# A change to a kernel

A Trainium2 kernel in raw Bass. Each change is traced through the code before it is run; then its result is given, and at the end why.

## The inputs

From the reference program:

~~~python
D_MODEL = 1024
BATCH = 1
SEQ = 256
DEPTH = 2
DEC_BATCH = 8
DEC_SEQ = 1
PAST_LEN = 2048
PAGE_SIZE = 128
N_MIXERS = 2
N_LRU_LAYERS = (DEPTH + 1) // 2
N_MLSTM_LAYERS = DEPTH // 2
CONV_W = 4
D_RNN = D_MODEL
LRU_BLOCKS = 16
LRU_BW = D_RNN // LRU_BLOCKS
LRU_C = 8.0
M_INNER = 2 * D_MODEL
M_HEADS = 4
M_HD = M_INNER // M_HEADS
QKV_BS = 4
M_CHUNK = 64
N_KEYS = 128
N_EXPERTS = N_KEYS * N_KEYS
P_HEADS = 8
P_DKEY = 256
P_HALF = P_DKEY // 2
P_TOPK = 16
PEER_BLOCK = 256
EPS = 1e-6
kernel_name = 'hybrid_rglru_mlstm_peer_adaln_step'
~~~

The reference program's inputs, by name, type and shape:

~~~text
x_prompt: float32 [1, 256, 1024]
x_sample: float32 [8, 1, 1024]
c_prompt: float32 [1, 1024]
c_sample: float32 [8, 1024]
state_lru_h: float32 [1, 8, 1024]
state_lru_conv: float32 [1, 8, 3, 1024]
state_mlstm_C: float32 [1, 8, 4, 512, 512]
state_mlstm_n: float32 [1, 8, 4, 512]
state_mlstm_m: float32 [1, 8, 4]
state_mlstm_conv: float32 [1, 8, 3, 2048]
w_ada: float32 [2, 1024, 6144]
b_ada: float32 [2, 6144]
norm_mix: float32 [2, 1024]
norm_ffn: float32 [2, 1024]
norm_f: float32 [1024]
lru_w_in: float32 [1, 1024, 2048]
lru_conv_w: float32 [1, 4, 1024]
lru_conv_b: float32 [1, 1024]
lru_w_a: float32 [1, 16, 64, 64]
lru_b_a: float32 [1, 1024]
lru_w_i: float32 [1, 16, 64, 64]
lru_b_i: float32 [1, 1024]
lru_lambda: float32 [1, 1024]
lru_w_out: float32 [1, 1024, 1024]
ml_w_in: float32 [1, 1024, 4096]
ml_conv_w: float32 [1, 4, 2048]
ml_conv_b: float32 [1, 2048]
ml_w_q: float32 [1, 512, 4, 4]
ml_w_k: float32 [1, 512, 4, 4]
ml_w_v: float32 [1, 512, 4, 4]
ml_w_ig: float32 [1, 6144, 4]
ml_b_ig: float32 [1, 4]
ml_w_fg: float32 [1, 6144, 4]
ml_b_fg: float32 [1, 4]
ml_skip: float32 [1, 2048]
ml_ln_g: float32 [1, 2048]
ml_w_out: float32 [1, 2048, 1024]
peer_w_q: float32 [2, 1024, 2048]
peer_keys: float32 [2, 8, 2, 128, 128]
peer_u: float32 [2, 16384, 1024]
peer_v: float32 [2, 16384, 1024]
~~~

## The kernel

This version passes the check below. Parts that the changes do not touch are left out, as marked.

~~~python
from contextlib import ExitStack
import concourse.bass as bass
from concourse import mybir
ALU = mybir.AluOpType
ACT = mybir.ActivationFunctionType
F32 = mybir.dt.float32
F32R = mybir.dt.float32r
U32 = mybir.dt.uint32
AX_X = mybir.AxisListType.X
P = 128
TILE = 1024
SLOTS = 8
HALVES = 4
PAIRS = SLOTS // 2
# ... lines 15 to 21 left out
def column_layout(D, D_RNN, M_INNER):
    at, out = 0, {}
# ... lines 24 to 32 left out
def tile_plan(D, D_RNN, M_INNER, DEPTH, N_KEYS):
    kd, kr, km = D // P, D_RNN // P, M_INNER // P
    at, first = 0, {}
# ... lines 36 to 39 left out
        first[name] = at
        at += n
    return first, at
def half_plan(D, D_RNN, M_INNER, N_KEYS):
    kd, kr, km = D // P, D_RNN // P, M_INNER // P
    at, first = 0, {}
# ... lines 46 to 48 left out
        first[name] = at
# ... lines 50 to 52 left out
def decoder_step(nc, stream, cols_d, consts_d, c_d, x_d, lru_h_d, lru_conv_d, ml_conv_d, ml_n_d, gates_d, C_d,
# ... lines 54 to 56 left out
    NSMP = lru_conv_d.shape[3]
    NPR = TOK - NSMP
    KM = ml_conv_d.shape[1]
    D, M_INNER = NC * P, KM * P
    HEADS = 4
    HC = KM // HEADS
    MHD = M_INNER // HEADS
    NSEQ = NSMP + 1
    KEYS = P
# ... lines 66 to 68 left out
    FIRST, NTILES = tile_plan(D, D, M_INNER, 2, KEYS)
    HALF = half_plan(D, D, M_INNER, KEYS)
# ... lines 71 to 73 left out
    with ExitStack() as ctx:
        def sb(name, shape, dt=F32):
            return ctx.enter_context(nc.sbuf_tensor(name, shape, dt))
        def sem(name):
            return ctx.enter_context(nc.semaphore(name))
# ... lines 79 to 104 left out
        w_hi, w_lo = w_parts[:, 0], w_parts[:, 1]
        g_hi, g_lo = g_parts[:, 0], g_parts[:, 1]
        ps = ctx.enter_context(nc.psum_tensor("ps", [P, 8, BANK], F32))
# ... lines 108 to 117 left out
        def scr(at, *shape):
            n = 1
            for s in shape:
                n *= s
            assert at + n <= 6144
            v = SCR[:, at:at + n]
            names = "abcd"[:len(shape)]
            if len(shape) == 1:
                return v
            return v.rearrange(f"p ({' '.join(names)}) -> p {' '.join(names)}", **dict(zip(names[1:], shape[1:])))
        def col(name, i=0, n=1):
            return cols[:, COL[name][0] + i:COL[name][0] + i + n]
# ... lines 130 to 132 left out
        scale = scr(512, NC, NSEQ)
# ... lines 134 to 143 left out
        MT = KM * TOK
        xm = big(0, KM, 3 + NPR)
        xms = big(KM * (3 + NPR), KM, 4, NSMP)
        MB = KM * (3 + NPR) + KM * 4 * NSMP
        xc, qT, kT, vT = (big(MB + i * MT, KM, TOK) for i in range(4))
        hT = vT
# ... lines 150 to 152 left out
        Cbuf = [big(MB + (1 + i // 4) * MT + i % 4 * 2 * MHD, 2, MHD) for i in range(8)]
        CBUFS = len(Cbuf)
        UNITS = 2 * NSMP * HEADS
        RB = VB + 4 * M_INNER
        assert RB == V_AT
        Cq = big(RB, MHD)
        v_raw = hT.rearrange("p c t -> p (c t)")
        GB = RB + M_INNER
# ... lines 161 to 173 left out
        qn = big(GB, KM, NSMP)
        qs = big(GB + 128, KM, NSMP)
        one_col = big(GB + 256, 2 * HEADS * NSMP - 1)
        em = big(0, HEADS, NPR)
# ... lines 178 to 185 stand in the diff
        mu_s = big(MT + KM * NSMP, HEADS, NSMP)
        std_s = big(MT + KM * NSMP + HEADS * NSMP, HEADS, NSMP)
        exp_f, zero, Frow, t_a, t_b, t_c = (scr(i * TOK, TOK) for i in range(6))
        G = big(0, KEYS, TOK)
# ... lines 190 to 202 left out
        ssum = scr(1944, NB, PH)
        EXP_ROWS, FREE_ROW = (40, 72, (TB + 16 * TOK + 2 * 2048) // TOK // 8 * 8), TC // TOK // 8 * 8
        picks = scr(0, NB, 3, PICKS)
        pickT = scr(1152, 3, TOK)
        minus_w = scr(0, TOK)
        OH = 4
        BY_ACT = 3
        oh_j = [scr(2048 + i * 1024, 4, KEYS) for i in range(OH)]
        oh_i = [scr(2048 + i * 1024 + 512, 4, KEYS) for i in range(OH)]
        pair_in = [sem(f"pair_in{i}") for i in range(PAIRS)]
        pairs_used = sem("pairs_used")
# ... lines 214 to 257 left out
        st_done = sem("st_done")
# ... lines 259 to 262 left out
        den_done = sem("den_done")
        num_done = sem("num_done")
        num_read = sem("num_read")
# ... lines 266 to 272 stand in the diff
        C_in = [sem(f"C_in{i}") for i in range(CBUFS)]
        C_out = [sem(f"C_out{i}") for i in range(CBUFS)]
        vb_done = sem("vb_done")
# ... lines 276 to 279 left out
        one_col_ready = sem("one_col_ready")
        qs_ready = sem("qs_ready")
        C_scaled = sem("C_scaled")
# ... lines 283 to 288 stand in the diff
        Cq_turned = sem("Cq_turned")
        hT_ready = sem("hT_ready")
        mu_done = sem("mu_done")
# ... lines 292 to 296 left out
        z_ready = sem("z_ready")
# ... lines 298 to 315 left out
        hi_ready = sem("hi_ready")
        lo_ready = [sem("lo_even_ready"), sem("lo_odd_ready")]
# ... lines 318 to 325 left out
        def u_tile_at(l, row):
            if mixed(l, row):
                k = 2 * (row - MIXED[0])
                return FIRST["u0_ada1"] + k, HALF["u0_ada1"] + 2 * k
            name, k = ("u0_end", row - MIXED[1]) if l == 0 and row >= MIXED[1] else (f"u{l}", row)
            return FIRST[name] + k, HALF[name] + 2 * k
        def half_of(n, half):
# ... lines 333 to 340 stand in the diff
        npr_ready = sem("npr_ready")
        block = ctx.enter_context(nc.Block())
        GROUPS = TOK // 4
# ... lines 344 to 346 left out
        def _(sp):
            def pair(n, slot):
                sp.dma_start(ring[:, 2 * slot:2 * slot + 2, :].rearrange("p a b -> p (a b)"),
# ... lines 350 to 363 stand in the diff
                pe.wait_ge(pair_in[(n0 + k) // 2 % PAIRS], (r + (n0 + k) // SLOTS + 1) * 16)
            def w_at(n0, k, c):
                return ring[:, (n0 + k) % SLOTS, c * P:(c + 1) * P]
            def begins(ins, n0, k):
                if (n0 + k) % 2 == 0:
                    ins.then_inc(pairs_used, 1)
            def mm(out, lhsT, rhs, start=True, stop=True, shared=False):
                return nc.tensor.matmul(out, lhsT, rhs, start=start, stop=stop, skip_group_check=shared)
            def split_chunk(out, n, j0, rounds=0, start=True, stop=True, v_row=None, norm=None):
                for half in range(2):
                    j = j0 + half
                    pe.wait_ge(lo_ready[half], rounds * SLOTS + (j // 2 + 1))
                    for i in range(4):
                        c = 4 * half + i
                        w = (w_hi[:, j % HALVES, i * P:(i + 1) * P], w_lo[:, j % HALVES, i * P:(i + 1) * P])
                        if v_row is None:
                            x_hi, x_lo = h_hi[:, c, :], h_lo[:, c, :]
                            first, end = start and c == 0, stop and c == NC - 1
                        else:
                            x_hi, x_lo = g_hi[:, v_row % 2, :], g_lo[:, v_row % 2, :]
                            out, first, end = ps[:, c, 0:TOK], start, stop
                        if norm is not None:
                            pe.wait_ge(h_ready, norm * NC + c + 1)
                        last = mm(out, w[0], x_hi, first, False)
# ... lines 388 to 411 left out
            def ada_tile(n, c, j0, rounds=0):
                for half in range(2):
                    j = j0 + half
                    pe.wait_ge(lo_ready[half], rounds * SLOTS + (j // 2 + 1))
# ... lines 416 to 436 left out
            for k in range(2 * NC):
# ... lines 438 to 441 left out
                if k > 0 and 2 * k % NC == 0:
                    part = 1 + 2 * k // NC
# ... lines 444 to 465 left out
            def peer(l):
# ... lines 467 to 489 left out
                def u_rows(r, first_row):
                    for k in range(SLOTS):
# ... lines 492 to 496 left out
                        rounds = r * 2 if mix else r
# ... lines 498 to 562 left out
            for j in range(3):
                need(n0, 2 * j)
                for c in range(KM):
# ... lines 566 to 570 left out
                    if j == 2 or c == 0:
                        first = mm(ps[:, 4 + n % 4, NPR:TOK], w, tokens(j, c, NPR, TOK))
# ... lines 573 to 612 left out
            last.then_inc(st_done, 1)
# ... lines 614 to 647 left out
            for hd in range(HEADS):
                for c in range(HC):
                    last = mm(ps[:, 7, P + hd * NSMP:P + (hd + 1) * NSMP], ones, qn[:, hd * HC + c, :],
                              c == 0, c == HC - 1)
# ... lines 652 to 656 left out
            def prompt_C(n):
                hd = n // HC
                if n >= 2:
                    pe.wait_ge(cp_copied, n - 1)
                for t in range(2):
                    mm(ps[:, 7, NPR + n:NPR + n + 1], kt[:, t, n * P:(n + 1) * P], ones[:, 0:1], t == 0, t == 1)
                for t in range(2):
                    last = mm(ps[:, 5 + n % 2, :], kt[:, t, n * P:(n + 1) * P],
                              vt[:, t, hd * MHD:(hd + 1) * MHD], t == 0, t == 1)
                last.then_inc(cp_done, 1)
            def spread_v(m):
                b, hd = m // HEADS, m % HEADS
                if m >= 2:
                    pe.wait_ge(C_new, 2 * (m - 2) + 2)
                mm(ps[:, m % 2, :], v_pick[:, b:b + 1].to_broadcast([2 * NSMP, P]),
                   v_stack[:, hd * MHD:(hd + 1) * MHD]).then_inc(vb_done, 1)
# ... lines 673 to 680 stand in the diff
                    o = ps[:, 2 + i, hd % 2 * NPR:(hd % 2 + 1) * NPR]
                    for c in range(HC):
                        last = mm(o, ones, src[:, hd * HC + c, 0:NPR], c == 0, c == HC - 1)
                last.then_inc(ready, 1)
            n0 = FIRST["ml_z"]
            spread_v(0)
            for m in range(NSMP * HEADS):
                if m + 1 < NSMP * HEADS:
                    spread_v(m + 1)
                if m < KM:
                    if m >= 2:
                        pe.wait_ge(z_ready, m - 1)
                    split_chunk(ps[:, 2 + m % 2, 0:TOK], n0 + m, HALF["ml_z"] + 2 * m)
# ... lines 694 to 697 left out
                for i in range(2):
                    if m == AT_MU + i:
                        pe.wait_ge(z_ready, KM)
                        head_sums(i, hT, mu_done)
                    if m == AT_VAR + i:
# ... lines 703 to 706 left out
            for e in range(HC):
# ... lines 708 to 710 left out
            last.then_inc(Cq_turned, 1)
            pe.wait_ge(hT_ready, 1)
            mm(ps[:, 2, 0:KM * NSMP], ones, hT[:, :, NPR:TOK]).then_inc(mu_done, 1)
# ... lines 714 to 719 stand in the diff
        @block.scalar
        def _(act):
            def flat(v):
                return v.rearrange("p c t -> p (c t)")
            def func(to, of, f, **kw_):
                return nc.scalar.activation(to, of, f, **kw_)
            def high(n, j0, rounds=0):
                act.wait_ge(pair_in[n // 2 % PAIRS], (rounds + n // SLOTS + 1) * 16)
                for half in range(2):
                    j = j0 + half
                    if j >= HALVES or not isinstance(rounds, int):
                        act.wait_ge(half_used, rounds * (2 * SLOTS) + (j - HALVES + 1))
                    func(w_hi[:, j % HALVES, :], half_of(n, half), ACT.Copy).then_inc(hi_ready, 1)
            def tile_used(j0, rounds=0):
                act.wait_ge(half_used, rounds * (2 * SLOTS) + (j0 + 2))
            act.dma_start(c_sb, c_d).then_inc(cond_in, 16)
            for to, of in ((cols[:], cols_d), (consts[:], consts_d), (x[:], x_d), (h0, lru_h_d)):
                act.dma_start(to, of).then_inc(inputs_in, 16)
# ... lines 738 to 740 left out
            func(c_parts[:, :, 0:NSEQ], c_sb, ACT.Copy).then_inc(c_hi_ready, 1)
            for t in range(NC):
                high(t, HALF["ada0"] + 2 * t)
            act.wait_ge(inputs_in, 16 * 5)
            def norm(n, stage=None):
# ... lines 746 to 754 left out
                if stage:
                    act.wait_ge(h_made, n * (NC + 1) + 1)
                    func(h_hi[:, :, NPR:TOK], h_raw[n][:, :, NPR:TOK], ACT.Copy).then_inc(h_hi_ready, 1)
# ... lines 758 to 767 left out
            func(lam8[:], col("lru_lambda", 0, NC), ACT.Abs).then_inc(lam_abs, 1)
            act.wait_ge(lam_abs, 1)
            func(lam8[:], lam8[:], ACT.Exp, scale=-1.0).then_inc(lam_exp, 1)
            norm(0, "lru_in")
            n0, j0 = FIRST["lru_in"], HALF["lru_in"]
# ... lines 773 to 782 left out
            for g, (to, bias) in enumerate(((ra, "lru_b_a"), (ig, "lru_b_i"))):
                for c in range(NC):
                    n = g * NC + c
                    act.wait_ge(lgate_done, n + 1)
                    func(to[:, c, :], ps[:, n % 6, 0:TOK], ACT.Sigmoid, bias=col(bias, c)).then_inc(lgate_act, 1)
            act.wait_ge(loga_ready, 1)
            for hf in HALVES_OF_NC:
                func(flat(ra[:, hf, :]), flat(la[:, hf, :]), ACT.Exp).then_inc(a_ready, 1)
            for i, hf in enumerate(HALVES_OF_NC):
                act.wait_ge(a_ready, i + 1)
                func(flat(la[:, hf, :]), flat(la[:, hf, :]), ACT.Tanh, scale=-1.0).then_inc(a_ready, 1)
            for i, hf in enumerate(HALVES_OF_NC):
                act.wait_ge(tt_ready, i + 1)
                func(flat(la[:, hf, :]), flat(la[:, hf, :]), ACT.Sqrt).then_inc(sqrt_ready, 1)
            def peer(l):
# ... lines 798 to 805 stand in the diff
                for k in range(2 * PH):
                    if k + 2 < 2 * PH:
                        high(n0 + k + 2, j0 + 2 * k + 4)
                    tile_used(j0 + 2 * k)
                    func(pq[:, k, :], ps[:, k % 4, 0:TOK], ACT.Copy).then_inc(pq_ready[l], 1)
                n = 0
                for b, (t0, nb) in enumerate(BLOCKS):
                    for q in range(4):
                        act.wait_ge(sc_done[l], n + 1)
                        func(flat(S[0:nb, b, 4 * q:4 * q + 4, :]), ps[0:nb, 4 + n % 4, :], ACT.Copy)\
# ... lines 816 to 824 left out
                def rows(r, first_row):
                    for row in range(first_row, first_row + SLOTS):
                        mix = mixed(l, row)
                        rounds = r * 2 if mix else r
                        for i in range(2 if mix else 1):
                            ahead = tile_of[row] + i + 2
                            if ahead < len(order):
# ... lines 832 to 838 left out
                at = 0
                for until in sorted({*EXP_ROWS, *MIXED, FREE_ROW, KEYS}):
# ... lines 841 to 846 left out
                    at = until
# ... lines 848 to 891 left out
            for k in range(KM + 2):
                if k + 2 < KM:
                    high(n0 + k + 2, j0 + 2 * k + 4)
                if k < KM:
                    tile_used(j0 + 2 * k)
                    last_tap(xc, xm, xms, k, KM, k % 4, "ml_conv_w", "ml_conv_b").then_inc(mx_copied, 1)
                if k >= 2:
                    act.wait_ge(conv_ready, k - 1)
                    func(xc[:, k - 2, :], xc[:, k - 2, :], ACT.Silu).then_inc(xc_ready, 1)
            n = 0
            for j, to in enumerate((qT, kT, vT)):
                for c in range(KM):
                    act.wait_ge(qkv_done, n + 1)
                    func(to[:, c, :], ps[:, 4 + n % 4, 0:TOK], ACT.Copy,
                         scale=float(MHD) ** -0.5 if j == 1 else 1.0).then_inc(qkv_act, 1)
# ... lines 907 to 910 left out
            func(exp_f[0:HEADS], exp_f[0:HEADS], ACT.Exp, scale=-1.0).then_inc(gate_exp, 1)
            n = 0
            for to, factor, nblocks in ((kt, float(MHD) ** -0.5, 2), (vt, 1.0, 3)):
                for b in range(nblocks):
                    nb = BLOCKS[b][1]
                    for q in range(KM // 4):
# ... lines 917 to 920 left out
                        else:
                            o = slice(q * BANK, (q + 1) * BANK)
                            func(v_stack[:, o], ps[0:2 * NSMP, n % 4, :], ACT.Copy,
                                 scale=col("v_sign")[0:2 * NSMP]).then_inc(v_signed, 1)
                            func(v_raw[0:2 * NSMP, o], ps[0:2 * NSMP, n % 4, :], ACT.Copy).then_inc(vk_copied, 1)
# ... lines 926 to 928 left out
            for i in range(2):
                last = func(flat(em[:, 2 * i:2 * i + 2, :]), ps[:, 6 + i, :], ACT.Exp, scale=-1.0)
            last.then_inc(em_ready, 1)
            act.wait_ge(rows_ready, 1)
            func(flat(srow[0:HEADS]), flat(srow[0:HEADS]), ACT.Exp).then_inc(srow_exp, 1)
# ... lines 934 to 941 left out
            n0, j0 = FIRST["ml_z"], HALF["ml_z"]
            for k in range(2):
                high(n0 + k, j0 + 2 * k)
            def scale_C(m):
                b, hd = m // HEADS, m % HEADS
                for q in range(2):
                    u = 2 * m + q
                    act.wait_ge(C_in[u % CBUFS], 16 * (u // CBUFS + 1))
                    C_u = flat(Cbuf[u % CBUFS])
                    func(C_u, C_u, ACT.Copy, scale=bc[:, hd, 0, b:b + 1]).then_inc(C_scaled, 1)
# ... lines 952 to 960 stand in the diff
                    k = m - 1
                    if k + 2 < KM:
                        high(n0 + k + 2, j0 + 2 * k + 4)
                    tile_used(j0 + 2 * k)
                    func(z[:, k, :], ps[:, 2 + k % 2, 0:TOK], ACT.Silu).then_inc(z_ready, 1)
                if m + 1 < NSMP * HEADS:
                    scale_C(m + 1)
                scale_rd(m)
# ... lines 969 to 979 stand in the diff
                        func(hsq[:, 8 * i:8 * i + 8, :], hT[:, 8 * i:8 * i + 8, 0:NPR], ACT.Square)\
                            .then_inc(hsq_ready, 1)
                    if m == AT_SQRT + i:
                        act.wait_ge(hvar_ready, i + 1)
                        func(flat(hstd[:, 2 * i:2 * i + 2]), flat(hstd[:, 2 * i:2 * i + 2]), ACT.Sqrt)\
                            .then_inc(hstd_ready, 1)
            act.wait_ge(hvar_ready, 3)
            func(flat(std_s), flat(std_s), ACT.Sqrt).then_inc(hstd_ready, 1)
            peer(1)
            norm(4)
        @block.gpsimd
        def _(pool):
            def joined(v):
# ... lines 993 to 1002 stand in the diff
                with pool.Fori(0, POOL_ROWS // SLOTS) as r:
                    for k in range(SLOTS):
                        j = j0 + 2 * k + 1
                        pool.wait_ge(hi_ready, r * (2 * SLOTS) + (j + 1))
                        nc.gpsimd.tensor_tensor(w_lo[:, j % HALVES, :], half_of(FIRST[f"u{l}"] + k, 1),
                                                w_hi[:, j % HALVES, :].bitcast(F32), ALU.subtract)\
                            .then_inc(lo_ready[1], 1)
            def differences(l):
                iota3 = iota.unsqueeze(1).to_broadcast([P, BY_ACT, KEYS])
                def build(r, s):
                    if not (isinstance(r, int) and r == 0):
                        pool.wait_ge(route_done[l], r * OH + (s + 1 - OH))
                    i3 = pickT[:, 0, bass.ds(r * (4 * OH) + 4 * s, BY_ACT)].unsqueeze(2)\
                        .to_broadcast([P, BY_ACT, KEYS])
                    nc.gpsimd.tensor_tensor(oh_i[s][:, 0:BY_ACT, :], iota3, i3, ALU.subtract)\
# ... lines 1018 to 1021 left out
                with pool.Fori(1, GROUPS // OH) as r:
# ... lines 1023 to 1034 left out
            pool.dma_start(nst, ml_n_d).then_inc(ml_inputs_in, 16)
            pool.dma_start(joined(xms[:, :, 0:3, :]), joined(ml_conv_d)).then_inc(ml_inputs_in, 16)
            pool.wait_ge(conv_ready, KM)
            pool.dma_start(ml_conv_p_o, xm[:, :, NPR:NPR + 3]).then_inc(ml_conv_stored, 16)
# ... lines 1039 to 1063 stand in the diff
            differences(1)
            pool.wait_ge(y_ready, 1)
# ... lines 1066 to 1073 stand in the diff
        def _(dve):
            count = [0]
            def link(ins):
                count[0] += 1
                ins.then_inc(dve_seq, 1)
                dve.wait_ge(dve_seq, count[0])
            vec = nc.vector
            tt, ts, stt = vec.tensor_tensor, vec.tensor_scalar, vec.scalar_tensor_tensor
            def flat(v):
                return v.rearrange("p c t -> p (c t)")
            def low(n, j0, r=0, halves=2):
                for half in range(halves):
                    j = j0 + half
                    dve.wait_ge(hi_ready, r * (2 * SLOTS) + (j + 1))
                    tt(w_lo[:, j % HALVES, :], half_of(n, half), w_hi[:, j % HALVES, :].bitcast(F32),
                       ALU.subtract).then_inc(lo_ready[half], 1)
            def tile_used(j0):
                dve.wait_ge(half_used, j0 + 2)
            def copy_part(l, j0):
                tile_used(j0)
                for half in range(2):
                    vec.tensor_copy(ada_rows[l][half][0:2 * NSEQ, :], ps[0:2 * NSEQ, 4 + half, :])\
                        .then_inc(ada_copied, 1)
            def minus_softplus(out, raw, e, z_, z2, p, scale_):
                link(ts(z_, e, 2.0, None, ALU.add))
                link(vec.reciprocal(z_, z_))
# ... lines 1100 to 1111 left out
            def norm(n, gain, l, part, stage):
# ... lines 1113 to 1118 left out
                ts(rstd, ps[:, 0, 0:TOK], 1.0 / D, EPS, ALU.mult, ALU.add).then_inc(ms_ready, 1)
                dve.wait_ge(rms_ready, n + 1)
                link(vec.reciprocal(rstd, rstd))
                hs_ = h[:, :, NPR:TOK]
                link(tt(hs_, x[:, :, NPR:TOK], rstd[:, NPR:TOK].unsqueeze(1).to_broadcast([P, NC, NSMP]), ALU.mult))
                link(tt(hs_, hs_, scale[:, :, 1:NSEQ], ALU.mult))
                tt(hs_, hs_, shift[:, :, 1:NSEQ], ALU.add).then_inc(h_made, 1)
                for c in range(NC + 2):
# ... lines 1127 to 1132 left out
                    if c >= 2:
                        dve.wait_ge(h_hi_ready, n * (NC + 1) + c)
                        stt(h_lo[:, c - 2, 0:NPR], h[:, c - 2, 0:NPR], shift[:, c - 2, 0:1],
                            h_hi[:, c - 2, 0:NPR].bitcast(F32), ALU.add, ALU.subtract).then_inc(h_ready, 1)
# ... lines 1137 to 1168 left out
            def modulation(l, first, n, seen):
                tt(mod[l][:, first:first + n, :],
                   ps[:, 7, first * NSEQ:(first + n) * NSEQ].rearrange("p (c s) -> p c s", s=NSEQ),
                   over_tokens(col(f"b_ada{l}", first, n), NSEQ), ALU.add).then_inc(mod_ready, 1)
# ... lines 1173 to 1198 left out
            for i, hf in enumerate(HALVES_OF_NC):
                dve.wait_ge(a_ready, i + 3)
                link(tt(bx[:, hf, :], ra[:, hf, :], ra[:, hf, :], ALU.mult))
                stt(la[:, hf, :], bx[:, hf, :], 1.0, la[:, hf, :], ALU.add, ALU.mult).then_inc(tt_ready, 1)
# ... lines 1203 to 1218 left out
            def peer(l):
# ... lines 1220 to 1223 left out
                def low_row():
                    row = rows[0]
                    if row < KEYS:
                        n, j = u_tile_at(l, row)
                        if row == POOL_ROWS:
                            dve.wait_ge(lo_ready[1], j // 2)
# ... lines 1230 to 1237 left out
                for b, (t0, nb) in enumerate(BLOCKS):
# ... lines 1239 to 1276 left out
                    tt(picks[0:nb, b, 2, :].rearrange("p (a k) -> p a k", a=PH), tp,
                       tp[:, :, 0:1].to_broadcast([nb, PH, TOPK]), ALU.subtract).then_inc(top_ready[l], 1)
# ... lines 1279 to 1339 left out
                def v_rows(r):
                    for k in range(SLOTS):
                        low(FIRST[f"v{l}"] + k, HALF[f"v{l}"] + 2 * k, r)
                        dve.wait_ge(g_hi_ready[l], r * SLOTS + (k + 1))
                        tt(g_lo[:, k % 2, :], BIG[:, bass.ds(r * (SLOTS * TOK) + k * TOK, TOK)],
                           g_hi[:, k % 2, :].bitcast(F32), ALU.subtract).then_inc(g_lo_ready[l], 1)
# ... lines 1346 to 1352 left out
            for k in range(1, KM + 1):
# ... lines 1354 to 1358 left out
                tap(xc, xm, xms, k - 1, KM, "ml_conv_w", 2).then_inc(conv_ready, 1)
            vec.tensor_copy(xm_twice.rearrange("p c (r b) -> p c r b", r=2),
                            xms[:, :, 3, :].unsqueeze(2).to_broadcast([P, KM, 2, NSMP])).then_inc(xm_twice_ready, 1)
            H_ = slice(0, HEADS)
            dve.wait_ge(gate_done, 1)
            vec.tensor_copy(Frow[0:2 * HEADS], ps[0:2 * HEADS, 4, 0:TOK]).then_inc(gate_rows, 1)
            ts(irow[H_], ps[H_, 4, 0:TOK], col("ml_b_ig")[H_], None, ALU.add)
            dve.wait_ge(gate_done, 2)
            ts(frow[H_], ps[H_, 5, 0:TOK], col("ml_b_fg")[H_], None, ALU.add).then_inc(gate_raw, 1)
            vec.tensor_copy(qs, qT[:, :, NPR:TOK]).then_inc(qs_ready, 1)
            vec.tensor_copy(kw, kT[:, :, NPR:TOK]).then_inc(qs_ready, 1)
            link(vec.memset(one_col, 0.0))
            vec.memset(one_col[:, HEADS * NSMP - 1:HEADS * NSMP], 1.0).then_inc(one_col_ready, 1)
            tt(v_pick[:], ident[0:2 * NSMP, 0:NSMP], ident[0:2 * NSMP, NSMP:2 * NSMP], ALU.add).then_inc(v_sel_ready, 1)
# ... lines 1373 to 1385 left out
            for q in range(KM // 4):
# ... lines 1387 to 1389 left out
                stt(vq, v_raw[0:2 * NSMP, q * BANK:(q + 1) * BANK], col("v_low")[0:2 * NSMP], vq.bitcast(F32),
                    ALU.mult, ALU.add).then_inc(v_stacked, 1)
# ... lines 1392 to 1398 left out
            vec.tensor_copy(gcol, ps[:, 6, 0:2 * HEADS]).then_inc(wexp_in, 1)
            dve.wait_ge(sbc_done, 1)
            link(vec.tensor_copy(bc.rearrange("p a b c -> p (a b c)"), ps[:, 7, 0:HEADS * 3 * NSMP]))
            def per_head(v):
                return v.rearrange("p (a c) b -> p a c b", a=HEADS)
            def factor_of(i):
                return bc[:, :, i, :].unsqueeze(2).to_broadcast([P, HEADS, HC, NSMP])
            link(tt(per_head(nst), per_head(nst), factor_of(0), ALU.mult))
            dve.wait_ge(qs_ready, 2)
            link(tt(per_head(kw), per_head(kw), factor_of(1), ALU.mult))
            link(tt(nst, nst, kw, ALU.add))
            tt(qn, qs, nst, ALU.mult).then_inc(sqn_ready, 1)
            dve.wait_ge(w_ready, 1)
            dve.wait_ge(st_done, 1)
# ... lines 1413 to 1415 left out
            for hd in range(HEADS):
                for b in range(2):
                    e0 = NPR - 1 if b == 0 else NPR + P - 1
                    kh = kt[:, b, hd * MHD:(hd + 1) * MHD]
                    last = ts(kh, kh, Wt[:, hd, e0:e0 + 1], None, ALU.mult)
            last.then_inc(kw_ready, 1)
            dve.wait_ge(den_done, 1)
            dve.wait_ge(em_ready, 1)
            for i in range(2):
# ... lines 1425 to 1432 stand in the diff
                   em[:, hd:hd + 1, :].to_broadcast([P, HC, NPR]), ALU.mult).then_inc(num_read, 1)
            dve.wait_ge(sden_done, 1)
            sd = ps[:, 7, P:P + HEADS * NSMP].rearrange("p (a b) -> p a b", a=HEADS)
            link(stt(sden, sd, -1.0, bc[:, :, 2, :], ALU.mult, ALU.max))
# ... lines 1437 to 1443 stand in the diff
                for q in range(2):
                    u = 2 * m + q
                    dve.wait_ge(C_scaled, u + 1)
                    for i in range(2):
                        C_i = Cbuf[u % CBUFS][:, i, :]
                        last = stt(C_i, ps[:, m % 2, :], kw[:, hd * HC + 2 * q + i, b:b + 1], C_i, ALU.mult, ALU.add)
# ... lines 1450 to 1466 stand in the diff
                        dve.wait_ge(mu_done, i + 1)
                        for j in range(2):
                            ph = part[:, j * HC:(j + 1) * HC]
                            last = stt(ph, ps[:, 2 + i, j * NPR:(j + 1) * NPR].unsqueeze(1)
                                       .to_broadcast([P, HC, NPR]), -1.0 / MHD, ph, ALU.mult, ALU.add)
                        last.then_inc(hc_ready, 1)
                    if m == AT_MS + i:
                        dve.wait_ge(var_done, i + 1)
                        ts(flat(hstd[:, 2 * i:2 * i + 2]), ps[:, 2 + i, :], 1.0 / MHD, EPS, ALU.mult, ALU.add)\
                            .then_inc(hvar_ready, 1)
                    if m == AT_SCALE + i:
# ... lines 1478 to 1497 stand in the diff
            def each_sample(name):
                return col(name, 0, KM).unsqueeze(2).to_broadcast([P, KM, NSMP])
            def head_sum(to, bank):
                link(vec.tensor_reduce(to, ps[:, bank, 0:KM * NSMP].rearrange("p (a c b) -> p a b c", a=HEADS, c=HC),
                                       AX_X, ALU.add))
            hs_ = hT[:, :, NPR:TOK]
            dve.wait_ge(Cq_turned, 1)
            tt(per_head(hs_), ps[:, 0, 0:KM * NSMP].rearrange("p (c a b) -> p a c b", a=HEADS, c=HC),
# ... lines 1506 to 1508 left out
            link(ts(mu_s, mu_s, -1.0 / MHD, None, ALU.mult))
            link(tt(per_head(hs_), per_head(hs_), each_chunk(mu_s), ALU.add))
            tt(hsq_s, hs_, hs_, ALU.mult).then_inc(hsq_ready, 1)
            dve.wait_ge(var_done, 3)
            head_sum(std_s, 3)
            ts(std_s, std_s, 1.0 / MHD, EPS, ALU.mult, ALU.add).then_inc(hvar_ready, 1)
            dve.wait_ge(hstd_ready, 3)
            link(vec.reciprocal(std_s, std_s))
            link(tt(per_head(hs_), per_head(hs_), each_chunk(std_s), ALU.mult))
# ... lines 1518 to 1523 stand in the diff
            ts(rstd, ps[:, 0, 0:TOK], 1.0 / D, EPS, ALU.mult, ALU.add).then_inc(ms_ready, 1)
            dve.wait_ge(rms_ready, 5)
            link(vec.reciprocal(rstd, rstd))
            for c in range(NC):
                last = stt(h_raw[4][:, c, :], x[:, c, :], col("norm_f", c), rstd, ALU.mult, ALU.mult)
            last.then_inc(y_ready, 1)
def kernel(**inputs):
# ... lines 1531 to 1535 left out
    T, D = xpr.shape[1:]
    B = xsm.shape[0]
    DR, MI = a["lru_w_out"].shape[1], a["ml_w_out"].shape[1]
    NC, KM = D // P, MI // P
# ... lines 1540 to 1553 left out
    first, n_tiles = tile_plan(D, DR, MI, 2, P)
# ... lines 1555 to 1580 left out
    put("ml_z", tiles(w_in[:, MI:]))
# ... lines 1582 to 1646 left out
~~~

## The check

Each version is built for the chip and then run in the instruction-level simulator with its race detector on. The run must end, and the outputs must be finite and agree with the reference within bounds. A version can fail by a data race, a semaphore race, a deadlock, NaN or inf, wrong values, a read of memory that it has not written, or a refusal by the build. The simulator fills memory that was never written with NaN and refuses most reads of bytes that still belong to an earlier tile. The race detector takes semaphore waits and drains, with what follows from them, as order. Queue order serves between TensorE's matmuls and transposes, except in the row-tile case below; on another engine it does not order a compute instruction's write after an earlier compute instruction's read, whatever the distance. It also counts as data races, when nothing orders them, two engines on one PSUM bank and 32-partition quadrant, reads included; two matmuls from different row tiles of one tiling mode into one bank and quadrant; and two Pool instructions in which different Q7 cores both read or both write the same 16 partitions, the cores being counted from each operand's start partition. A wait on an engine's compute instruction covers its earlier compute instructions. Most reads of SBUF or PSUM bytes last written under another tensor's name are refused, padding included.

## Change 1, to the kernel above

~~~diff
--- before.py
+++ after.py
@@ -178,8 +178,9 @@
         Wt = scr(0, HEADS, 384)
         Sw = scr(1536, HEADS, 384)
         xm_twice = scr(4096, KM, 2 * NSMP)
-        rd = scr(0, MHD)
-        Cst = scr(1024, 2, MHD)
+        rd = [scr(0, MHD), scr(MHD, MHD)]
+        rd_more = scr(2 * MHD, MHD)
+        Cst = scr(3 * MHD, MHD)
         hsq = scr(2048, KM, NPR)
         hstd = big(GB + 384, HEADS, NPR)
         hsq_s = big(MT, KM, NSMP)
@@ -266,7 +267,7 @@
         kw_ready = sem("kw_ready")
         cp_done = sem("cp_done")
         cp_copied = sem("cp_copied")
-        cp_stored = [sem(f"cp_stored{i}") for i in range(2)]
+        cp_stored = sem("cp_stored")
         sbc_done = sem("sbc_done")
         sqn_ready = sem("sqn_ready")
         sden_done = sem("sden_done")
@@ -283,6 +284,10 @@
         C_new = sem("C_new")
         rd_scaled = sem("rd_scaled")
         rd_ready = sem("rd_ready")
+        rd_summed = sem("rd_summed")
+        hn_ready = sem("hn_ready")
+        hn_skipped = sem("hn_skipped")
+        hn_gated = sem("hn_gated")
         C_read = sem("C_read")
         skip_ready = sem("skip_ready")
         Cq_copied = sem("Cq_copied")
@@ -333,8 +338,7 @@
             return ring[:, n % SLOTS, half * BANK:(half + 1) * BANK]
         def C_uses(i):
             return len(range(i, UNITS, CBUFS))
-        AT_MU, AT_CENTRE, AT_SQUARE, AT_VAR, AT_MS, AT_SQRT, AT_SCALE, AT_SKIP, AT_Z = \
-            17, 18, 19, 21, 22, 23, 24, 26, 28
+        AT_MU, AT_CENTRE, AT_SQUARE, AT_VAR, AT_MS, AT_SQRT, AT_SCALE = 17, 18, 19, 21, 22, 23, 24
         POOL_ROWS = MIXED[0]
         lam_abs = sem("lam_abs")
         ml_conv_stored = sem("ml_conv_stored")
@@ -350,14 +354,50 @@
                              stream[n]).then_inc(pair_in[slot], 16)
             for n in range(PAIRS):
                 pair(n, n)
+            def rounds_of_pairs(first, end):
+                with sp.Fori(first, end) as r:
+                    for s in range(PAIRS):
+                        sp.wait_ge(pairs_used, r * PAIRS + (s - PAIRS + 1))
+                        pair(r * PAIRS + s, s)
+            def pairs(first, end):
+                for n in range(first, end):
+                    sp.wait_ge(pairs_used, n - PAIRS + 1)
+                    pair(n, n % PAIRS)
+            def half_C(C, u):
+                return C[u // 2][:, u % 2 * 2 * MHD:(u % 2 + 1) * 2 * MHD]
+            def flat(v):
+                return v.rearrange("p a b -> p (a b)")
+            def load_C(u):
+                sp.dma_start(flat(Cbuf[u % CBUFS]), half_C(C_d, u)).then_inc(C_in[u % CBUFS], 16)
             rounds = NTILES // 2 // PAIRS
-            with sp.Fori(1, rounds) as r:
-                for s in range(PAIRS):
-                    sp.wait_ge(pairs_used, r * PAIRS + (s - PAIRS + 1))
-                    pair(r * PAIRS + s, s)
-            for n in range(rounds * PAIRS, NTILES // 2):
-                sp.wait_ge(pairs_used, n - PAIRS + 1)
-                pair(n, n % PAIRS)
+            z0 = FIRST["ml_z"] // 2
+            ahead = z0 + PAIRS - 1
+            rounds_of_pairs(1, ahead // PAIRS)
+            pairs(ahead // PAIRS * PAIRS, ahead)
+            sp.wait_ge(qs_ready, 2)
+            sp.wait_ge(st_done, 1)
+            for u in range(CBUFS):
+                load_C(u)
+            LAG = 3
+            for u in range(UNITS):
+                sp.wait_ge(C_new, u + 1)
+                sp.dma_start(half_C(C_s_o, u), flat(Cbuf[u % CBUFS])).then_inc(C_out[u % CBUFS], 16)
+                if u % 4 == 3:
+                    n = u // 4
+                    sp.wait_ge(cp_copied, n + 1)
+                    sp.dma_start(C_p_o[n], Cst).then_inc(cp_stored, 16)
+                    if n < KM // 2:
+                        pairs(ahead + n, ahead + n + 1)
+                old = u - LAG
+                if old >= 0 and old + CBUFS < UNITS:
+                    sp.wait_ge(rd_ready, old + 1)
+                    sp.wait_ge(C_out[old % CBUFS], 16 * (old // CBUFS + 1))
+                    load_C(old + CBUFS)
+            ahead += KM // 2
+            again = -(-ahead // PAIRS)
+            pairs(ahead, again * PAIRS)
+            rounds_of_pairs(again, rounds)
+            pairs(rounds * PAIRS, NTILES // 2)
         @block.tensor
         def _(pe):
             def need(n0, k, r=0):
@@ -673,8 +713,8 @@
             def read_C(m):
                 b, hd = m // HEADS, m % HEADS
                 at = 2 * HEADS * NSMP // 2 - 1 - (hd * NSMP + b)
-                pe.wait_ge(rd_ready, m + 1)
-                mm(ps[0:HEADS * NSMP, 4, :], one_col[:, at:at + HEADS * NSMP], rd,
+                pe.wait_ge(rd_summed, m + 1)
+                mm(ps[0:HEADS * NSMP, 4, :], one_col[:, at:at + HEADS * NSMP], rd[m % 2],
                    m == 0, m == NSMP * HEADS - 1).then_inc(C_read, 1)
             def head_sums(i, src, ready):
                 for hd in (2 * i, 2 * i + 1):
@@ -714,6 +754,7 @@
             pe.wait_ge(hsq_ready, 3)
             mm(ps[:, 3, 0:KM * NSMP], ones, hsq_s).then_inc(var_done, 1)
             pe.wait_ge(mly_ready, 1)
+            pe.wait_ge(hn_gated, KM // 2)
             residual_out("ml_out", hT, KM)
             peer(1)
             norm_sum(4)
@@ -798,8 +839,7 @@
                 norm(2 * l + 1, f"wq{l}")
                 if l == 1:
                     act.wait_ge(stores, 16 * 6)
-                    for i in range(2):
-                        act.wait_ge(cp_stored[i], 16 * KM // 2)
+                    act.wait_ge(cp_stored, 16 * KM)
                     for i in range(CBUFS):
                         act.wait_ge(C_out[i], 16 * C_uses(i))
                 n0, j0 = FIRST[f"wq{l}"], HALF[f"wq{l}"]
@@ -952,9 +992,15 @@
             def scale_rd(m):
                 b, hd = m // HEADS, m % HEADS
                 act.wait_ge(C_new, 2 * m + 1)
+                if m >= 2:
+                    act.wait_ge(C_read, m - 1)
+                func(rd[m % 2], Cbuf[2 * m % CBUFS][:, 0, :], ACT.Copy, scale=qs[:, hd * HC, b:b + 1])\
+                    .then_inc(rd_scaled, 1)
+                act.wait_ge(C_new, 2 * m + 2)
                 if m >= 1:
-                    act.wait_ge(C_read, m)
-                func(rd, Cbuf[2 * m % CBUFS][:, 0, :], ACT.Copy, scale=qs[:, hd * HC, b:b + 1]).then_inc(rd_scaled, 1)
+                    act.wait_ge(rd_summed, m)
+                func(rd_more, Cbuf[(2 * m + 1) % CBUFS][:, 0, :], ACT.Copy, scale=qs[:, hd * HC + 2, b:b + 1])\
+                    .then_inc(rd_scaled, 1)
             scale_C(0)
             for m in range(NSMP * HEADS):
                 if 1 <= m <= KM:
@@ -969,11 +1015,12 @@
                 if m % 2 == 0:
                     n = m // 2
                     act.wait_ge(cp_done, n + 1)
-                    if n >= 2:
-                        act.wait_ge(cp_stored[n % 2], 16 * (n // 2))
-                    func(Cst[:, n % 2, :], ps[:, 5 + n % 2, :], ACT.Copy).then_inc(cp_copied, 1)
-                if m < KM:
-                    func(xc[:, m, :], xc[:, m, :], ACT.Copy, scale=col("ml_skip", m)).then_inc(skip_ready, 1)
+                    if n >= 1:
+                        act.wait_ge(cp_stored, 16 * n)
+                    func(Cst, ps[:, 5 + n % 2, :], ACT.Copy).then_inc(cp_copied, 1)
+                if KM <= m < KM + KM // 2:
+                    for c in (2 * (m - KM), 2 * (m - KM) + 1):
+                        func(xc[:, c, :], xc[:, c, :], ACT.Copy, scale=col("ml_skip", c)).then_inc(skip_ready, 1)
                 for i in range(2):
                     if m == AT_SQUARE + i:
                         act.wait_ge(hc_ready, i + 1)
@@ -993,10 +1040,6 @@
                 return v.rearrange("p c j b -> p c (j b)")
             def flat(v):
                 return v.rearrange("p a b -> p (a b)")
-            def half_C(C, u):
-                return C[u // 2][:, u % 2 * 2 * MHD:(u % 2 + 1) * 2 * MHD]
-            def load_C(u):
-                pool.dma_start(flat(Cbuf[u % CBUFS]), half_C(C_d, u)).then_inc(C_in[u % CBUFS], 16)
             def low_rows(l):
                 j0 = HALF[f"u{l}"]
                 pool.wait_ge(lo_ready[1], j0 // 2)
@@ -1039,25 +1082,36 @@
             pool.dma_start(joined(ml_conv_s_o), joined(xms[:, :, 1:4, :])).then_inc(ml_conv_stored, 16)
             pool.wait_ge(rows_ready, 1)
             pool.dma_start(m_o, mrow[0:HEADS, NPR - 1:TOK]).then_inc(stores, 16)
-            pool.wait_ge(qs_ready, 2)
-            pool.wait_ge(st_done, 1)
-            for u in range(CBUFS):
-                load_C(u)
             pool.wait_ge(sqn_ready, 1)
             pool.dma_start(n_s_o, nst).then_inc(stores, 16)
-            LAG = 4
-            for u in range(UNITS):
-                pool.wait_ge(C_new, u + 1)
-                pool.dma_start(half_C(C_s_o, u), flat(Cbuf[u % CBUFS])).then_inc(C_out[u % CBUFS], 16)
-                if u % 4 == 3:
-                    n = u // 4
-                    pool.wait_ge(cp_copied, n + 1)
-                    pool.dma_start(C_p_o[n], Cst[:, n % 2, :]).then_inc(cp_stored[n % 2], 16)
-                old = u - LAG
-                if old >= 0 and old + CBUFS < UNITS:
-                    pool.wait_ge(rd_ready, old // 2 + 1)
-                    pool.wait_ge(C_out[old % CBUFS], 16 * (old // CBUFS + 1))
-                    load_C(old + CBUFS)
+            def low_z(k):
+                j = HALF["ml_z"] + 2 * k + 1
+                pool.wait_ge(hi_ready, j + 1)
+                nc.gpsimd.tensor_tensor(w_lo[:, j % HALVES, :], half_of(FIRST["ml_z"] + k, 1),
+                                        w_hi[:, j % HALVES, :].bitcast(F32), ALU.subtract).then_inc(lo_ready[1], 1)
+            def sum_rd(m):
+                pool.wait_ge(rd_ready, 2 * m + 2)
+                nc.gpsimd.tensor_tensor(rd[m % 2], rd[m % 2], rd_more, ALU.add).then_inc(rd_summed, 1)
+            def finish_h(k):
+                pool.wait_ge(hn_ready, 2 * k + 2)
+                pool.wait_ge(skip_ready, KM)
+                of = (slice(None), slice(2 * k, 2 * k + 2), slice(0, NPR))
+                nc.gpsimd.tensor_tensor(hT[of], hT[of], xc[of], ALU.add).then_inc(hn_skipped, 1)
+                pool.wait_ge(hn_skipped, k + 1)
+                nc.gpsimd.tensor_tensor(hT[of], hT[of], z[of], ALU.mult).then_inc(hn_gated, 1)
+            pool.wait_ge(lo_ready[1], HALF["ml_z"] // 2)
+            for k in range(2):
+                low_z(k)
+            for m in range(NSMP * HEADS):
+                if m >= 1:
+                    sum_rd(m - 1)
+                if 1 <= m < KM - 1:
+                    low_z(m + 1)
+                if m > AT_SCALE:
+                    finish_h(m - AT_SCALE - 1)
+            sum_rd(NSMP * HEADS - 1)
+            for k in range(NSMP * HEADS - AT_SCALE - 1, KM // 2):
+                finish_h(k)
             pool.wait_ge(npr_ready, 1)
             pool.dma_start(n_p_o, npr).then_inc(stores, 16)
             low_rows(1)
@@ -1066,8 +1120,7 @@
             pool.dma_start(y_o, h_raw[4]).then_inc(stores, 16)
             pool.wait_ge(stores, 16 * 7)
             pool.wait_ge(ml_conv_stored, 16 * 2)
-            for i in range(2):
-                pool.wait_ge(cp_stored[i], 16 * KM // 2)
+            pool.wait_ge(cp_stored, 16 * KM)
             for i in range(CBUFS):
                 pool.wait_ge(C_out[i], 16 * C_uses(i))
         @block.vector
@@ -1425,8 +1478,8 @@
                 e = flat(em[:, 2 * i:2 * i + 2, :])
                 link(stt(e, ps[:, 4 + i, :], -1.0, e, ALU.mult, ALU.max))
                 link(tt(e, ps[:, 4 + i, :], e, ALU.max))
-            link(vec.reciprocal(flat(em), flat(em)))
             for hd in range(HEADS):
+                link(vec.reciprocal(em[:, hd, :], em[:, hd, :]))
                 dve.wait_ge(num_done, hd + 1)
                 tt(hT[:, hd * HC:(hd + 1) * HC, 0:NPR],
                    ps[:, hd % 2 * 2:hd % 2 * 2 + 2, :].rearrange("p a (b t) -> p (a b) t", b=2),
@@ -1437,7 +1490,7 @@
             link(tt(sden, sd, sden, ALU.max))
             link(vec.reciprocal(sden, sden))
             for k in range(2):
-                low(FIRST["ml_z"] + k, HALF["ml_z"] + 2 * k)
+                low(FIRST["ml_z"] + k, HALF["ml_z"] + 2 * k, halves=1)
             def update_C(m):
                 b, hd = m // HEADS, m % HEADS
                 dve.wait_ge(vb_done, m + 1)
@@ -1450,17 +1503,17 @@
                     last.then_inc(C_new, 1)
             def sum_rd(m):
                 b, hd = m // HEADS, m % HEADS
-                dve.wait_ge(rd_scaled, m + 1)
-                for c in range(1, HC):
-                    link(stt(rd, Cbuf[(2 * m + c // 2) % CBUFS][:, c % 2, :], qs[:, hd * HC + c, b:b + 1], rd,
-                             ALU.mult, ALU.add))
-                dve.sem_inc(rd_ready, 1)
+                for q, to in enumerate((rd[m % 2], rd_more)):
+                    u = 2 * m + q
+                    dve.wait_ge(rd_scaled, u + 1)
+                    stt(to, Cbuf[u % CBUFS][:, 1, :], qs[:, hd * HC + 2 * q + 1, b:b + 1], to, ALU.mult, ALU.add)\
+                        .then_inc(rd_ready, 1)
             for m in range(NSMP * HEADS):
                 update_C(m)
                 if m >= 1:
                     sum_rd(m - 1)
                 if 1 <= m < KM - 1:
-                    low(FIRST["ml_z"] + m + 1, HALF["ml_z"] + 2 * m + 2)
+                    low(FIRST["ml_z"] + m + 1, HALF["ml_z"] + 2 * m + 2, halves=1)
                 for i in range(2):
                     part = hT[:, 8 * i:8 * i + 8, 0:NPR]
                     if m == AT_CENTRE + i:
@@ -1478,20 +1531,12 @@
                         dve.wait_ge(hstd_ready, i + 1)
                         hs_ = hstd[:, 2 * i:2 * i + 2]
                         link(vec.reciprocal(hs_, hs_))
-                        ph = part.rearrange("p (a c) t -> p a c t", a=2)
-                        link(tt(ph, ph, hs_.unsqueeze(2).to_broadcast([P, 2, HC, NPR]), ALU.mult))
-                    if m == AT_SKIP + i:
-                        dve.wait_ge(skip_ready, KM)
                         for c in range(8 * i, 8 * i + 8):
-                            last = stt(hT[:, c, 0:NPR], hT[:, c, 0:NPR], col("ml_ln_g", c), xc[:, c, 0:NPR],
-                                       ALU.mult, ALU.add)
-                        link(last)
-                    if m == AT_Z + i:
-                        dve.wait_ge(z_ready, KM)
-                        tt(part, part, z[:, 8 * i:8 * i + 8, 0:NPR], ALU.mult)
+                            stt(hT[:, c, 0:NPR], hT[:, c, 0:NPR], col("ml_ln_g", c), hstd[:, c // HC, :],
+                                ALU.mult, ALU.mult).then_inc(hn_ready, 1)
             sum_rd(NSMP * HEADS - 1)
             vec.tensor_copy(npr, ps[:, 7, NPR:NPR + KM]).then_inc(npr_ready, 1)
-            dve.wait_ge(C_read, UNITS // 2)
+            dve.wait_ge(C_read, UNITS)
             vec.tensor_copy(Cq[0:HEADS * NSMP], ps[0:HEADS * NSMP, 4, :]).then_inc(Cq_copied, 1)
             def each_chunk(v):
                 return v.unsqueeze(2).to_broadcast([P, HEADS, HC, NSMP])
@@ -1518,6 +1563,7 @@
             link(tt(hs_, hs_, each_sample("ml_ln_g"), ALU.mult))
             link(tt(hs_, hs_, xc[:, :, NPR:TOK], ALU.add))
             tt(hs_, hs_, z[:, :, NPR:TOK], ALU.mult).then_inc(mly_ready, 1)
+            dve.wait_ge(lo_ready[1], HALF["wq1"] // 2)
             residual(2, 1, 2)
             peer(1)
             dve.wait_ge(ssq_done, 5)
~~~

### Trace

1. The diff, hunk by hunk.
- Scratch: `rd` becomes two slots (0..1023), `rd_more` is 1024..1535 and `Cst` is one buffer at 1536..2047. `hsq` stays at 2048.
- Semaphores: `cp_stored` becomes single; `rd_summed`, `hn_ready`, `hn_skipped` and `hn_gated` are new.
- `AT_SKIP` and `AT_Z` go.
- SP takes over the C loads and stores and the prompt C store, with ring pairs interleaved. LAG goes from 4 to 3.
- PE: `read_C` waits on `rd_summed` and reads `rd[m % 2]`; a `hn_gated` wait precedes `residual_out`.
- ACT: final waits change, `scale_rd` makes two products, `Cst` is single, skip scaling moves to m = 16..23.
- Pool: the C traffic goes; `low_z`, `sum_rd` and `finish_h` arrive; the tail wait changes.
- DVE: reciprocal per head, `low(..., halves=1)`, `sum_rd` is two instructions, scaling gives `hn_ready`, the `C_read` wait becomes `UNITS`, and a `lo_ready[1]` wait is added.

2. Sizes. DEC_BATCH = 8 gives NSMP = 8, HEADS = 4, so there are 32 values of m. `UNITS = 2 * NSMP * HEADS` = 64. MHD = 512, KM = 16, CBUFS = 8. The scratch slots do not overlap each other, and `Cst` ends exactly where `hsq` begins.

3. Can ACT overwrite `rd` or `rd_more` too early? For m = 2, `rd[0]` waits `C_read` >= 1, so PE has read m = 0. `rd_more` waits `rd_summed` >= m, so Pool's add for m-1 has read it. DVE waits `rd_scaled` u+1 before its `stt`, and Pool waits `rd_ready` 2m+2 before adding. At m = 31 the values are 63 and 64 for `rd_scaled`, then 64 for `rd_ready`. The buffer chain closes through `act.wait_ge(rd_summed, m)` and `act.wait_ge(C_read, m - 1)`.

4. Do the C buffers refill safely? SP at u = 3 has old = 0: it waits `rd_ready` 1 and `C_out[0]` 16, then loads unit 8. `rd_ready` old+1 follows DVE's read of that very unit, and DVE had waited for ACT's read of it. At u = 58, old = 55 loads unit 63, the last. In the other direction, ACT at m = 3 needs units 8 and 9. They are loaded at u = 3 and 4, which need `C_new` 4 and 5, from m = 1 and 2. No cycle arises there.

5. Does ring traffic stall behind C traffic? `ahead` is z0+3, so pairs z0..z0+2 (ml_z tiles 0..5) are requested before C starts. Pair z0+3+n follows u = 4n+3, in update m = 2n+1. For n <= 4 its first tile 6+2n is wanted by ACT at m = 5+2n. It needs `pairs_used` z0+n, belonging to earlier tiles. For n = 7 the pair is z0+10 at u = 31. The remaining pairs continue from z0+11 through `pairs(ahead, again * PAIRS)`, `rounds_of_pairs(again, rounds)` and `pairs(rounds * PAIRS, NTILES // 2)`, so none is skipped or repeated.

6. `Cst` is now single. ACT at m = 2n waits `cp_stored` 16n; store n-1 is issued at u = 4n-1 = 2m-1, after `C_new` 2m from update m-1. ACT supplied `scale_C(m-1)` at m-2 and the product it needs earlier, so this wait can be met. One store is in flight at a time, so the single semaphore cannot mix increments of two DMAs. The total is 16 stores, 256 = 16 * KM.

7. Pool's half of the split. `low_z(m + 1)` waits `hi_ready` j+1, from ACT's `high` at iteration m. ACT at m waits `rd_summed` m, which Pool gives at its iteration m after `low_z(m)`, fed by ACT iteration m-1. This is no cycle. `lo_ready[1]` changes hands: Pool first waits `HALF["ml_z"] // 2`, and DVE waits `HALF["wq1"] // 2` before continuing. ACT prints no `high` between ml_z and `peer(1)`, which fits wq1 being the next split matrix; `half_plan`'s list is left out.

8. `finish_h`. At m = 25 Pool waits `hn_ready` 2 and `skip_ready` 16. DVE gives 8 at m = 24 and 8 more at m = 25; ACT gives 16 skips in m = 16..23. k runs 0..6 in the loop and 7 afterwards, so `hn_gated` reaches 8 = KM // 2. The dependent multiply waits `hn_skipped`, as the Trainium skill's GPSIMD page asks only where another core's partitions are read, so here it is more than enough. All operands are SBUF.

9. DVE lost its waits on `skip_ready` and `z_ready`, yet its tail reads `xc[:, :, NPR:TOK]` and z. Is that unordered? DVE's final `sum_rd` waits `rd_scaled` 64, an ACT instruction at m = 31, behind the skip and z writes on ACT. A wait on an engine's compute instruction covers its earlier compute instructions, so this closes.

10. Now `dve.wait_ge(C_read, UNITS)`, before `vec.tensor_copy(Cq[0:HEADS * NSMP], ...)`. It needs 64. The increment is `mm(ps[0:HEADS * NSMP, 4, :], ..., rd[m % 2], m == 0, m == NSMP * HEADS - 1).then_inc(C_read, 1)`, one per `read_C(m)`. Values: m = 0 gives 1, m = 15 gives 16, m = 31 gives 32. Is there a second matmul per m? The old plan of one column product per m persists: `rd_more` is folded into `rd[m % 2]` by Pool, and `read_C` still has one `mm`.

11. Could the calls, left out at lines 694 to 697 and 703 to 706, make two per m? The start flag `m == 0` would then restart the accumulation, and `at` would add each row twice. Also `act.wait_ge(C_read, m - 1)` counts one per m, and the unchanged callers satisfied `UNITS // 2` = 32 with the same single increment. `rd_summed` likewise reaches just 32. The printed lines give a final `C_read` of 32.

12. Consequence: DVE stops at 32 < 64. `Cq_copied` is never raised, so the Cq turn, `hT_ready`, the sample norm and `mly_ready` do not happen. PE then waits for `Cq_copied` or, at the latest, `hT_ready`; ACT waits `hvar_ready` 3; Pool waits `hi_ready` in `low_rows(1)`. None of them can issue another `read_C`.

13. Weighing: steps 3 to 9 leave no earlier race on the printed lines. The wait for 64 on a semaphore that ends at 32 is met on every schedule. The forecast is a hang after the C loop.

Verdict before the run: it deadlocks (chance of passing: 3 in 100).

### Result

The version deadlocked.

~~~text
DeadlockException: Deadlock detected!
simulate(): machine quiescent with 42 timeline(s) still parked — deadlock:
  core 0 I-10417: parked on SemWait { wait: SyncWait { sync_type: semaphore, id: 204, ant_name: Some("hvar_ready"), wait_mode: sem_ge_imm, wait_value: Some(3), wait_reg: None }, receive_overhead_ns: 8 }
  core 0 I-12049: parked on SemWait { wait: SyncWait { sync_type: semaphore, id: 243, ant_name: Some("lo_odd_ready"), wait_mode: sem_ge_imm, wait_value: Some(432), wait_reg: None }, receive_overhead_ns: 8 }
  core 0 I-14949: parked on SemWait { wait: SyncWait { sync_type: semaphore, id: 195, ant_name: Some("C_read"), wait_mode: sem_ge_imm, wait_value: Some(64), wait_reg: None }, receive_overhead_ns: 7 }
[cut]
~~~

## Trying a fix

Step 10 found this fault: I-14949, parked on `C_read` for 64, is `dve.wait_ge(C_read, UNITS)`, while 32 `read_C` calls give 32. I-10417 (`hvar_ready`, 3) is ACT waiting downstream; the message is cut. The wait must count `UNITS // 2`.

~~~diff
--- before.py
+++ after.py
@@ -1537,5 +1537,5 @@
             sum_rd(NSMP * HEADS - 1)
             vec.tensor_copy(npr, ps[:, 7, NPR:NPR + KM]).then_inc(npr_ready, 1)
-            dve.wait_ge(C_read, UNITS)
+            dve.wait_ge(C_read, UNITS // 2)
             vec.tensor_copy(Cq[0:HEADS * NSMP], ps[0:HEADS * NSMP, 4, :]).then_inc(Cq_copied, 1)
             def each_chunk(v):
~~~

With 32 the wait is met by the last matmul of the accumulation, at m = 31, so `Cq` is copied complete and `Cq_copied`, `hT_ready` and `mly_ready` can follow. No buffer or increment changes. The remaining risk is a fault behind the hang: the handover of `lo_ready[1]` at `HALF["wq1"] // 2` rests on a left-out list, and scratch is reused in `peer(1)`. The printed orders hold there, so a pass is likely. Chance of passing: 90 in 100.

The patched version passed the check.

The run confirms that a wait for 32 is met and that the check finds no other fault behind the hang; the patched version was not run on a chip. The patch cures the fault and gives up no overlap and no part of the change. The try states "32 `read_C` calls" as fact, though the callers at lines 694 to 697 and 703 to 706 are left out. The printed lines show no other wait to mend.

## Why change 1 failed

The deciding rule is arithmetic from the code: a wait above the highest count that a semaphore reaches never ends. Before the change `UNITS // 2` matched one `read_C` per m. The change doubled `rd_scaled` and `rd_ready`, but `C_read`, which comes after Pool's merge, kept its count, and the new `rd_summed` also rises once per m. A chip would hang too (not run). The Trainium skill's page on debugging hangs lists unsatisfiable semaphore waits as a cause.

The trace in hindsight. The forecast was right, by the real cause: step 10 set 64 against 32, and step 12 followed it to the hang. One step is false in part. Step 12 says "Pool waits `hi_ready` in `low_rows(1)`"; `low_rows` first runs `pool.wait_ge(lo_ready[1], j0 // 2)`, and the message shows a wait for `lo_odd_ready` >= 432 parked, likely that one. The words "is met on every schedule" in step 13 hold only in the sense that every schedule reaches the wait; the wait for 64 is never satisfied. In step 8 "more than enough" speaks of the Q7 cores; the check still asks for the wait on `hn_skipped`, because the multiply reads and overwrites `hT[of]`, which the add before it wrote, and queue order on Pool does not order the two.

Step 11 infers one call of `read_C` per m, though the callers are left out; the message and the pass of the patched version support one per m. Step 7's account of what follows ml_z in `half_plan` also rests on left-out lines. Step 9's argument, that the wait on `rd_scaled` covers the skip and z writes, stands: the patched version passed with only the count repaired.

To carry over. When a change splits one step of a chain into two instructions, recount every semaphore along that chain separately, and compare each wait with the final number of increments. A stage after the point where the two results are merged again keeps its old count.
